# A change to a kernel

A Trainium2 kernel in raw Bass. Each change is traced through the code before it is run; then its result is given, and at the end why.

## The inputs

From the reference program:

~~~python
D_MODEL = 2048
BATCH = 1
SEQ = 256
DEPTH = 1
GRID_W = 64
N_MIXERS = 3
NORM_EPS = 1e-6
NEG_INF = -1e30
DA_HEADS = 8
DA_HEAD_DIM = 128
DA_WIDTH = DA_HEADS * 2 * DA_HEAD_DIM
DA_Q_BLOCK = 128
GLA_HEADS = 4
GLA_KEY_DIM = D_MODEL // 2
GLA_VAL_DIM = D_MODEL
GLA_DK = GLA_KEY_DIM // GLA_HEADS
GLA_DV = GLA_VAL_DIM // GLA_HEADS
GLA_GATE_RANK = 16
GLA_TAU = 16.0
GLA_CHUNK = 64
NA_HEADS = 64
NA_HEAD_DIM = 32
NA_WIDTH = NA_HEADS * NA_HEAD_DIM
NA_ROWS = 8
NA_COLS = 16
MOE_GROUPS = 4
MOE_EXPERTS_PER_GROUP = 8
MOE_EXPERTS = MOE_GROUPS * MOE_EXPERTS_PER_GROUP
MOE_TOP_K = 2
MOE_D_FF = 512
MOE_BLOCK = 128
kernel_name = "hybrid_diffattn_gla_natten_hmoe_encoder"
~~~

The reference program's inputs, by name, type and shape:

~~~text
x: float32 [1, 256, 2048]
c: float32 [1, 2048]
ada_w: float32 [1, 2048, 12288]
ada_b: float32 [1, 12288]
norm1_g: float32 [1, 2048]
norm2_g: float32 [1, 2048]
router_g_w: float32 [1, 2048, 4]
router_g_b: float32 [1, 4]
router_e_w: float32 [1, 2048, 32]
router_e_b: float32 [1, 32]
moe_w_gu: float32 [1, 32, 2048, 1024]
moe_w_d: float32 [1, 32, 512, 2048]
da_w_in: float32 [1, 2048, 6144]
da_w_out: float32 [1, 2048, 2048]
da_lam_q1: float32 [1, 128]
da_lam_k1: float32 [1, 128]
da_lam_q2: float32 [1, 128]
da_lam_k2: float32 [1, 128]
da_subln_g: float32 [1, 256]
gla_w_in: float32 [0, 2048, 6176]
gla_gate_w2_f: float32 [0, 16, 1024]
gla_gate_b_f: float32 [0, 1024]
gla_gate_w2_b: float32 [0, 16, 1024]
gla_gate_b_b: float32 [0, 1024]
gla_norm_g: float32 [0, 512]
gla_w_out: float32 [0, 2048, 2048]
na_w_in: float32 [0, 2048, 6144]
na_rpb: float32 [0, 64, 15, 31]
na_w_out: float32 [0, 2048, 2048]
final_g: float32 [2048]
~~~

## The kernel

This version passes the check below. Parts that the changes do not touch are left out, as marked.

~~~python
import math
from contextlib import ExitStack
import concourse.bass as bass
from concourse import mybir
P = 128
T = 256
TT = T // P
D = 2048
KT = D // P
HEADS, HD = 8, 128
VD = 2 * HD
EXPERTS, GROUPS, PER_GROUP = 32, 4, 8
FF = 512
FT = FF // P
SLOTS = 32
QUAD = 4
MAIN = EXPERTS // QUAD
EXTRA = 16
ITEMS = EXPERTS + EXTRA
# ... lines 20 to 30 left out
BIG = 1e30
class Chain:
    def __init__(self, engine, sem):
        self.engine, self.sem, self.base, self.n = engine, sem, 0, 0
    def link(self, ins):
        self.n += 1
        ins.then_inc(self.sem, 1)
        self.engine.wait_ge(self.sem, self.base + self.n)
    def start_loop(self, turn, per_turn):
        self.before, self.per_turn = self.base + self.n, per_turn
# ... lines 41 to 44 left out
def encoder_layer(nc, x, c, ada_w, ada_b, norm1_g, norm2_g, router_g_w, router_g_b, router_e_w, router_e_b,
# ... lines 46 to 48 left out
    ALU, ACT, AX = mybir.AluOpType, mybir.ActivationFunctionType, mybir.AxisListType
    X = AX.X
    ctx = ExitStack()
    with ctx:
# ... lines 53 to 64 left out
        before = sb("before", [P, P])
# ... lines 66 to 68 left out
        mod = sb("mod", [P, 96])
        a1 = sb("a1", [P, KT])
        a2 = sb("a2", [P, KT])
        silu_c = sb("silu_c", [P, KT])
        router_w = sb("router_w", [P, KT, GROUPS + EXPERTS])
        router_b = sb("router_b", [P, GROUPS + EXPERTS])
        slot_no = sb("slot_no", [P, SLOTS])
# ... lines 76 to 86 left out
        x_items = ada_ring[:, 2, :].rearrange("p (k s) -> p k s", k=KT)
        diag = ada_ring[:, 3, :].rearrange("p (k s) -> p k s", k=KT)
        gate1 = ada_ring[:, 2, :]
        def carve(start, *shape):
            n = math.prod(shape)
            v = arena[:, start:start + n]
            if len(shape) == 2:
                v = v.rearrange("p (a b) -> p a b", a=shape[0])
            if len(shape) == 3:
                v = v.rearrange("p (a b c) -> p a b c", a=shape[0], b=shape[1])
            return v
        q_t = carve(0, 2, 2, T)
        k_t = carve(1024, 2, 2, T)
        v_tok = carve(2048, 2, TT, VD)
        prob = carve(3072, TT, 2, T)
        prob_t = carve(4096, TT, TT, P)
        neg_dist = carve(4608, TT, T)
        o_norm = carve(5120, TT, VD)
        acc = carve(5632, 2, ADA_BLK)
        acc_more = carve(0, 2, ADA_BLK)
        acc_turn, acc_turn_last = region_a[:, 7 * ADA_BLK:], carve(4608, ADA_BLK)
        x_nat = held[:].rearrange("p (a d) -> p a d", a=TT)
        raw_vecs, raw_adab = o_norm[:, 0, 0:P], o_norm[:, 1, 0:P]
        raw_quads = carve(3072, RUN * P)
        o_items = carve(0, D)
        gate2 = carve(2048, D)
        sel = carve(4096, TT, QUAD, SLOTS)
        sel_w = carve(4352, TT, QUAD, SLOTS)
        sel_t = carve(4608, TT, P)
        hid_s = [carve(4864 + 128 * i, P) for i in range(4)]
        hid_t = carve(5376, FT, SLOTS)
        y_tmp = carve(5504, TT, T)
        rank1 = carve(6016, TT, ITEMS)
# ... lines 120 to 132 stand in the diff
        bias_part = arena[:, 6080:6116]
        extra_i = sb("extra_i", [P, EXTRA + 1], i32)
        psum = ctx.enter_context(nc.psum_tensor("psum", [P, 8, 512], f32))
        B_Q, B_K, B_V, B_S, B_AT, B_O, B_MOD = 0, 1, 2, 3, 5, 6, 7
        EARLY = ((0, 0), (0, 1), (1, 2), (0, 2), (1, 0), (1, 1))
        STEPS = ((0, 2), (2, 4), (4, 8), (8, 12), (12, 16))
        SHIFTED = (1, 2, 4, 6, 8)
# ... lines 140 to 146 stand in the diff
        PAIR_BANK = (B_AT, B_O, B_MOD, B_S)
        PAIR_AFTER = (3, 4, 4, 5)
        GATE1_BANK = (B_V, B_S, B_S + 1, B_MOD)
        B_G, B_GU, B_HT, B_D = 0, 4, 5, 6
        C_G, N1_G, F_G, SUB_G, LAM = 0, 16, 32, 48, 50
        QUAD_B, N2_QUAD = 2 * KT, 4 * KT
        SH1, SC1, G1, SH2, SC2, G2 = (KT * i for i in range(6))
        ssq, rstd = stat[:, 0:2], stat[:, 2:4]
        neg_max = stat[:, 4:8].rearrange("p (a b) -> p a b", a=2)
        den = stat[:, 8:12].rearrange("p (a b) -> p a b", a=2)
        rden = stat[:, 12:16].rearrange("p (a b) -> p a b", a=2)
        neg_lam = stat[:, 16:17]
        lam_tmp = stat[:, 17:21]
        osq, omid = stat[:, 21:23], stat[:, 23:25]
        ssq8 = stat[:, 26:42].rearrange("p (a b) -> p a b", a=2)
        w_loaded = [sem(f"w_loaded{i}") for i in range(RING)]
        spare_loaded = [sem(f"spare_loaded{i}") for i in range(len(SPARE))]
        half_loaded = sem("half_loaded")
        w_used = sem("w_used")
        early_loaded = [sem(f"early_loaded{i}") for i in range(6)]
        pair_loaded = [sem(f"pair_loaded{i}") for i in range(6)]
        early_done, part_done, part_kept, rest_done, rest_ready = map(
            sem, ("early_done", "part_done", "part_kept", "rest_done", "rest_ready"))
        ada_loaded = [sem(f"ada_loaded{i}") for i in range(ADA_CH)]
        ada_used = sem("ada_used")
        vecs_loaded, x_loaded, router_loaded, x_again = map(sem, ("vecs_loaded", "x_loaded", "router_loaded",
# ... lines 173 to 199 left out
        shifted, route_exp, assigned, ranked, tables_ready = map(
            sem, ("shifted", "route_exp", "assigned", "ranked", "tables_ready"))
        selw_ready, counted = sem("selw_ready"), sem("counted")
        sel_ready, selt_done, selt_copied, gathered, items_ready = map(
            sem, ("sel_ready", "selt_done", "selt_copied", "gathered", "items_ready"))
# ... lines 205 to 220 left out
        def early_cols(j):
            return slice(D * j, D * j + 2 * VD)
        def pair_cols(j):
            return slice(2 * VD + D * j, 4 * VD + D * j)
# ... lines 225 to 250 left out
        SECOND_GU, FIRST_DOWN, SECOND_DOWN = 4, 8, 10
        SCALED = 1024
        def last_block(q):
            s, at = moe_slot(None, SECOND_DOWN + q // 2), D * (q % 2)
            return ring[:, s, at:at + D].rearrange("p (k n) -> p k n", k=FT)
# ... lines 256 to 260 left out
        def load_spare(queue, i):
            m, j = SPARE[i]
            for half, dst in enumerate(spare_halves[i]):
                queue.dma_start(dst.rearrange("p (j x) -> p j x", j=1), w_gu(m)[:, j:j + 1, D * half:D * (half + 1)])\
# ... lines 265 to 280 left out
        def _(sp):
# ... lines 282 to 318 left out
            for kk in range(RUN):
                sp.dma_start(by_quad[:, kk, :, 0:GROUPS],
                             router_g_w[0].rearrange("(j p kk) n -> p kk j n", p=P, kk=RUN)[:, kk, :, :])\
                    .then_inc(router_loaded, 16)
                sp.dma_start(by_quad[:, kk, :, GROUPS:],
                             router_e_w[0].rearrange("(j p kk) n -> p kk j n", p=P, kk=RUN)[:, kk, :, :])\
                    .then_inc(router_loaded, 16)
            sp.dma_start(router_b[:, 0:GROUPS], router_g_b[0:1, :].to_broadcast([P, GROUPS])).then_inc(router_loaded, 16)
            sp.dma_start(router_b[:, GROUPS:],
                         router_e_b[0:1, :].to_broadcast([P, EXPERTS])).then_inc(router_loaded, 16)
# ... lines 329 to 340 left out
            def load_item(m, e, parts=range(RING), first=0):
                gu, dn = w_gu(e), w_d(e)
                for turn, j in enumerate(parts, first):
# ... lines 344 to 350 left out
                    elif j < 4:
# ... lines 352 to 367 left out
            with sp.If(extra_groups > 0):
                with sp.Fori(0, EXTRA // QUAD) as g:
                    with sp.If(g < extra_groups):
                        for j in range(QUAD):
                            e = sp.value_load(extra_i[0:1, bass.ds(g * QUAD + j, 1)], min_val=0, max_val=EXPERTS - 1)
# ... lines 373 to 375 left out
            with sp.Fori(QUAD, EXPERTS - 2) as e:
                load_item(extra_groups * QUAD + e, e)
            m = extra_groups * QUAD + (EXPERTS - 2)
            load_item(m, EXPERTS - 2, parts=range(4))
            load_item(m, EXPERTS - 1, parts=range(4), first=SECOND_GU)
            load_item(m, EXPERTS - 2, parts=(4, 5), first=FIRST_DOWN)
            dn = moe_w_d[0, EXPERTS - 1, :, :].rearrange("(j p kk) n -> p j kk n", p=P, kk=2)
            for q in range(4):
                sp.wait_ge(w_used, slot_free(m, SECOND_DOWN + q // 2))
                dst = last_block(q).rearrange("p (j kk) n -> p j kk n", kk=2)
                for j in range(2):
                    sp.dma_start(dst[:, j, :, :], dn[:, j, :, 512 * q:512 * (q + 1)]).then_inc(last_loaded[q], 16)
# ... lines 388 to 399 left out
        def _(gp):
# ... lines 401 to 408 left out
            nc.gpsimd.iota(slot_no[:], pattern=[[1, SLOTS]], base=1, channel_multiplier=0,
# ... lines 410 to 412 left out
            def load_ada(b, col, halves=False):
                for j in range(ADA_CH):
# ... lines 415 to 417 left out
                    dst = ada_ring[:, j, :].rearrange("p (k n) -> p k n", k=4)
                    for i in range(ADA_BLK // n):
                        gp.dma_start(dst[:, :, n * i:n * (i + 1)],
# ... lines 421 to 431 left out
            nc.gpsimd.tensor_tensor(diag, ident[:].unsqueeze(1).to_broadcast([P, KT, P]),
                                    mod[:, G1:G1 + KT].unsqueeze(2).to_broadcast([P, KT, P]), ALU.mult)\
# ... lines 434 to 436 left out
            nc.gpsimd.tensor_tensor(diag, ident[:].unsqueeze(1).to_broadcast([P, KT, P]),
                                    mod[:, G2:G2 + KT].unsqueeze(2).to_broadcast([P, KT, P]), ALU.mult)\
                .then_inc(diag_ready, 1)
            gp.wait_ge(gate_spread, 8)
            nc.gpsimd.tensor_tensor(diag, ident[:].unsqueeze(1).to_broadcast([P, KT, P]),
                                    vcols[:, F_G:F_G + KT].unsqueeze(2).to_broadcast([P, KT, P]), ALU.mult)\
# ... lines 443 to 445 left out
            for q in range(3):
                cols = slice(512 * q, 512 * (q + 1))
                gp.wait_ge(y_added, extra_groups * 8 + (8 * (MAIN - 1) + TT * q + TT))
                nc.gpsimd.tensor_tensor(x_res[:, :, cols], y_acc[:, :, cols],
                                        final_gain[:, cols].unsqueeze(1).to_broadcast([P, TT, 512]), ALU.mult)\
                    .then_inc(part_gained, 1)
        @block.tensor
        def _(pe):
# ... lines 454 to 486 left out
            for r in range(8):
# ... lines 488 to 491 left out
                for k in (2 * r, 2 * r + 1):
                    for a in range(TT):
                        at = (k % 2) * T + a * P
                        last = nc.tensor.transpose(psum[:, r % 4, at:at + P], x_tok[:, a, P * k:P * (k + 1)], ident[:])
                last.then_inc(x_transposed, 1)
            def scores(h, par):
                if h < 2:
                    pe.wait_ge(qkv_ready, 3 * h + 3)
                elif h < 4:
# ... lines 501 to 512 left out
            def transpose_probs(h):
# ... lines 514 to 517 left out
                for a in range(TT):
                    pe.wait_ge(a_ready, h * 2 + (a + 1))
                    for kk in range(TT):
                        at = (TT * a + kk) * P
                        last = nc.tensor.transpose(psum[:, B_AT, at:at + P], prob[:, a, 0, P * kk:P * (kk + 1)],
# ... lines 523 to 535 left out
            def transpose_out(h):
                for a in range(TT):
                    pe.wait_ge(o_normed, h * 2 + (a + 1))
                    for half in range(2):
                        at = half * T + a * P
                        last = nc.tensor.transpose(psum[:, B_AT, at:at + P], o_norm[:, a, P * half:P * (half + 1)],
# ... lines 542 to 712 left out
            def transpose_x1(ch):
# ... lines 714 to 716 left out
                for k in range(2):
                    for a in range(TT):
                        at = k * T + a * P
                        last = nc.tensor.transpose(psum[:, ch % 2, at:at + P], x_res[:, a, P * (2 * ch + k):P * (2 * ch + k + 1)],
                                                   ident[:])
                last.then_inc(x1_transposed, 1)
            def transpose_last(a):
                pe.wait_ge(x1_ready, PAIR + 2 * a + 2)
                pe.wait_ge(x1_copied, PAIR - 1 + a)
                for k in range(4):
                    cols = slice(P * (2 * PAIR + k), P * (2 * PAIR + k + 1))
# ... lines 728 to 789 left out
            for _ in range(KEEP_WARM):
                mm(psum[:, B_GU, 0:T], ident[:], x_res[:, 0, 0:T], start=True, stop=True)
            pe.wait_ge(assigned, 1)
            mm(psum[:, B_HT, 0:32], before[:], chosen[:, 0, :], start=True, stop=True)
            mm(psum[:, B_HT, 32:64], before[:], chosen[:, 1, :], start=True, stop=False)
            mm(psum[:, B_HT, 32:64], ones[:], chosen[:, 0, :], start=False, stop=True).then_inc(ranked, 1)
            mm(psum[:, B_D + 1, 0:32], ones[:], chosen[:, 0, :], start=True, stop=False)
            mm(psum[:, B_D + 1, 0:32], ones[:], chosen[:, 1, :], start=False, stop=True).then_inc(counted, 1)
            def moe_group(g, first=False, tail=False):
                pe.wait_ge(sel_ready, g + 1)
                if not first:
                    pe.wait_ge(y_added, g * 8)
                def gather(q):
                    for kk in range(4):
                        for a in range(TT):
                            k = 4 * q + kk
                            last = mm(psum[:, B_G + q, P * kk:P * (kk + 1)], x_res[:, a, P * k:P * (k + 1)],
                                      sel[:, a, :, :].rearrange("p a b -> p (a b)"), start=a == 0, stop=a == TT - 1)
                    last.then_inc(gathered, 1)
                def last_two():
                    m = g * QUAD + 2
                    for i, turn in ((2, 0), (3, SECOND_GU)):
                        for j in range(4):
# ... lines 813 to 816 left out
                            for kk in range(4):
                                k = 4 * j + kk
                                w = hidden_tiles(ring[:, s, 2 * FF * kk:2 * FF * (kk + 1)])
                                for n in range(4):
                                    last = mm(psum[32 * n:32 * n + 32, B_GU, 0:256].rearrange("p (a b) -> p a b", a=2),
                                              x_items[:, k, SLOTS * i:SLOTS * (i + 1)], w[:, :, n // 2, n % 2, :],
# ... lines 823 to 846 left out
                        pe.wait_ge(last_loaded[q], 32)
                        for k in range(FT):
                            for n in range(4):
                                last = mm(psum[32 * n:32 * n + 32, B_D + (q + 1) % 2, 0:P], hid_t2[:, k, :],
                                          last_block(q)[:, k, P * n:P * (n + 1)], start=k == 0, stop=k == FT - 1)
                        last.then_inc(last_d, 1)
                    def add(q):
                        pe.wait_ge(last_o, 4 * (q + 1))
                        for a in range(TT):
                            p = TT * q + a
                            if p >= 4:
                                pe.wait_ge(y_added, g * 8 + (p - 3))
                            mm(psum[:, B_G + p % 4, :], sel_t[:, a, :], o_items[:, 512 * q:512 * (q + 1)],
                               start=True, stop=True).then_inc(y_done, 1)
                    products(0)
                    products(1)
                    add(0)
                    products(2)
                    add(1)
                    products(3)
                    add(2)
                    add(3)
                gather(0)
                for i in range(2 if tail else QUAD):
                    m = g * QUAD + i
                    for j in range(4):
# ... lines 873 to 879 stand in the diff
                        else:
                            pe.wait_ge(w_loaded[s], moe_loads(m, j) * 16)
                        if halved:
                            pe.wait_ge(half_loaded, 16)
                        if i == 0:
                            pe.wait_ge(items_ready, g * 4 + (j + 1))
                        if j == 0 and not (first and i == 0):
                            pe.wait_ge(hid_ready, m)
                        for kk in range(4):
                            k = 4 * j + kk
                            row = half_home if halved and kk < 2 else ring[:, s, :]
                            w = hidden_tiles(row[:, 2 * FF * kk:2 * FF * (kk + 1)])
                            for n in range(4):
                                last = mm(psum[32 * n:32 * n + 32, B_GU, 0:256].rearrange("p (a b) -> p a b", a=2),
                                          x_items[:, k, SLOTS * i:SLOTS * (i + 1)],
                                          w[:, :, n // 2, n % 2, :] if spare is None else spare_gu(spare, kk, n),
# ... lines 896 to 901 stand in the diff
                        if not first:
                            pe.wait_ge(ht_copied, g * QUAD)
                        for a in range(TT):
                            last = nc.tensor.transpose(psum[:, B_HT, P * a:P * (a + 1)],
                                                       sel_w[:, a, :, :].rearrange("p a b -> p (a b)"), ident[:])
                        last.then_inc(selt_done, 1)
                    pe.wait_ge(hid_ready, m + 1)
                    if i == 0:
                        pe.wait_ge(selt_copied, g + 1)
                    nc.tensor.transpose(psum[:, B_HT, 0:P], hid_s[3], ident[:]).then_inc(ht_done, 1)
                    pe.wait_ge(ht_copied, m + 1)
                    if not (first and i < 2):
                        pe.wait_ge(o_ready, m * 4 - 4)
                    for j in (4, 5):
                        s = moe_slot(m, j)
                        w = ring[:, s, :].rearrange("p (k n f) -> p k n f", k=2, n=4)
                        pe.wait_ge(w_loaded[s], moe_loads(m, j) * 16)
                        for kk in range(2):
                            k = 2 * (j - 4) + kk
                            for n in range(4):
                                last = mm(psum[32 * n:32 * n + 32, B_D + i % 2, :], hid_t[:, k, :], w[:, kk, n, :],
                                          start=k == 0, stop=k == FT - 1)
                        last.then_inc(w_used, 1)
                    if first and i in (1, 2):
                        if i == 2:
                            pe.wait_ge(gate_ready, 8)
                        pe.wait_ge(diag_ready, i + 1)
                        for n in range(4):
                            spread_diag(n, B_G + n)
                if first:
# ... lines 932 to 935 left out
                for a in range(TT):
                    for n in range(4):
                        if first:
# ... lines 939 to 943 left out
                        mm(psum[:, B_G + n, :], sel_t[:, a, :], o_items[:, 512 * n:512 * (n + 1)],
                           start=True, stop=True).then_inc(y_done, 1)
            moe_group(0, first=True)
# ... lines 947 to 958 left out
        def _(act):
# ... lines 960 to 979 left out
            def copy_qkv(h, par, j):
                dst = (q_t, k_t, v_tok)[j][:, par, :, :].rearrange("p a b -> p (a b)")
# ... lines 982 to 984 left out
                elif n < 5:
# ... lines 986 to 988 left out
                A(dst, psum[:, B_Q + j if n is None else EARLY_BANK[n], :], ACT.Copy,
# ... lines 990 to 1023 left out
            def modulate(s):
                act.wait_ge(a1_ready, s + 1)
                act.wait_ge(mod_ready, SHIFTED[s])
                for k in range(*STEPS[s]):
                    A(h_t[:, k, :], h_t[:, k, :], ACT.Identity, scale=a1[:, k:k + 1],
                      bias=mod[:, SH1 + k:SH1 + k + 1]).then_inc(h_ready, 1)
# ... lines 1030 to 1082 left out
            for j in range(4):
                for a in range(TT):
                    cols = slice(512 * j, 512 * (j + 1))
# ... lines 1086 to 1117 left out
            def keep_spread(vec, first_spread, by_quads):
                for n in range(4):
                    act.wait_ge(gate_spread, first_spread + n)
                    dst, src = vec[:, 512 * n:512 * (n + 1)], psum[:, B_G + n, :]
                    if by_quads:
                        dst, src = by_feature(dst), by_tile(src)
                    A(dst, src, ACT.Copy).then_inc(gate_ready, 1)
            def moe_group(g, first=False, tail=False):
                for i in range(QUAD):
# ... lines 1127 to 1136 left out
                    dst = hid_t2 if tail and i == 3 else hid_t
                    A(dst.rearrange("p a b -> p (a b)"), psum[:, B_HT, 0:P], ACT.Copy).then_inc(ht_copied, 1)
                    if first and i == 1:
# ... lines 1140 to 1143 left out
                    if first and i == 2:
                        keep_spread(final_gain, 9, False)
            moe_group(0, first=True)
# ... lines 1147 to 1173 left out
        def _(dve):
# ... lines 1175 to 1197 left out
            def ada_chunk(b, par, j):
# ... lines 1199 to 1202 left out
                for kk in range(4):
                    k = 4 * j + kk
                    w = ada_ring[:, j, ADA_BLK * kk:ADA_BLK * (kk + 1)]
                    if k == 0:
                        ins = v.tensor_scalar(acc_b, w, silu_c[:, k:k + 1], None, ALU.mult)
                    else:
                        ins = v.scalar_tensor_tensor(out=acc_b, in0=w, scalar=silu_c[:, k:k + 1],
                                                     in1=acc_b, op0=ALU.mult, op1=ALU.add)
                    if kk < 3:
                        step.link(ins)
                ins.then_inc(ada_used, 1)
                dve.wait_ge(ada_used, b * ADA_CH + (j + 1))
            def keep_mod(b, par, col):
                dve.wait_ge(mod_summed, b + 1)
                v.tensor_tensor(mod[:, bass.ds(col, 4)], psum[:, B_MOD, 4 * par:4 * par + 4],
                                quads[:, bass.ds(col - QUAD_B, 4)], ALU.add).then_inc(mod_ready, 1)
            def keep_first(b):
                def by_vec(t, at):
                    return t[:, 0:2 * KT].rearrange("p (s k) -> p s k", s=2)[:, :, at]
                src = psum[:, B_MOD, 4 * (b % 2):4 * (b % 2) + 4]
                dve.wait_ge(mod_summed, b + 1)
                if b < 2:
                    at = slice(2 * b, 2 * b + 2)
                    v.tensor_tensor(by_vec(mod, at), src.rearrange("p (s k) -> p s k", s=2), by_vec(adab, at), ALU.add)\
                        .then_inc(mod_ready, 1)
                else:
                    at = slice(4 * (b // 2), 4 * (b // 2) + 4)
                    vec = SH1 if b % 2 else SC1
                    v.tensor_tensor(mod[:, vec + at.start:vec + at.stop], src, adab[:, vec + at.start:vec + at.stop],
                                    ALU.add).then_inc(mod_ready, 1)
# ... lines 1233 to 1235 left out
                v.scalar_tensor_tensor(out=a1[:, at], in0=mod[:, SC1 + at.start:SC1 + at.stop], scalar=1.0,
                                       in1=vcols[:, N1_G + at.start:N1_G + at.stop],
                                       op0=ALU.add, op1=ALU.mult).then_inc(a1_ready, 1)
# ... lines 1239 to 1241 left out
            v.tensor_scalar(rstd, ssq, 1.0 / D, EPS, ALU.mult, ALU.add).then_inc(x_mean, 1)
# ... lines 1243 to 1255 left out
            for n in range(3):
                at = slice(1024 * n, 1024 * (n + 1))
                step.link(v.tensor_tensor(region_a[:, 512:3584][:, at], region_a[:, 512:3584][:, at], held[:, at], ALU.add))
            def add_bias(h):
                step.link(v.tensor_scalar(neg_dist, neg_dist, 0.5, None, ALU.mult))
                for a in range(TT):
# ... lines 1262 to 1264 left out
                    v.tensor_tensor(prob[:, a, :, :], psum[:, B_S + a, :].rearrange("p (i k) -> p i k", i=2),
                                    neg_dist[:, a:a + 1, :].to_broadcast([P, 2, T]), ALU.add).then_inc(s_read, 1)
                    dve.wait_ge(s_read, h * 2 + (a + 1))
                    v.reduce_max(neg_max[:, a, :], prob[:, a, :, :], X, negate=True).then_inc(max_ready, 1)
            def combine(h):
                for a in range(TT):
# ... lines 1271 to 1274 left out
                    v.scalar_tensor_tensor(out=prob[:, a, 0, :], in0=prob[:, a, 1, :], scalar=rden[:, a, 1:2],
                                           in1=prob[:, a, 0, :], op0=ALU.mult, op1=ALU.add).then_inc(a_ready, 1)
            def out_rstd(h):
                dve.wait_ge(o_squared, h * 2 + 2)
                v.tensor_scalar(omid, osq, 1.0 / VD, EPS, ALU.mult, ALU.add).then_inc(o_mean, 1)
                dve.wait_ge(o_root, h + 1)
                v.reciprocal(omid, omid).then_inc(o_rstd, 1)
            def chunks(first, n):
                for at in range(first, first + n):
                    ada_chunk(at // ADA_CH, at // ADA_CH % 2, at % ADA_CH)
                    if at % ADA_CH == ADA_CH - 1 and at // ADA_CH > 8:
                        b = at // ADA_CH - 1
                        keep_mod(b, b % 2, 4 * b)
            def keep_rest(h, j):
# ... lines 1289 to 1292 left out
                dst = (q_t, k_t, v_tok)[j][:, h % 2, :, :].rearrange("p a b -> p (a b)")
                v.scalar_tensor_tensor(out=dst, in0=psum[:, B_Q + j, :], scalar=HD ** -0.5 if j == 0 else 1.0,
                                       in1=part0(h - 2, j), op0=ALU.mult, op1=ALU.add).then_inc(rest_ready, 1)
            def head(h, first, ahead=4):
                add_bias(h - 1)
                combine(h - 1)
                chunks(first, 8)
                out_rstd(h - 1)
                chunks(first + 8, ahead)
# ... lines 1302 to 1332 left out
            out_rstd(HEADS - 1)
            ada_chunk(23, 1, 3)
            dve.wait_ge(mod_ready, 23)
            step.link(v.scalar_tensor_tensor(out=a2[:], in0=mod[:, SC2:SC2 + KT], scalar=1.0,
                                             in1=quads[:, N2_QUAD:N2_QUAD + KT], op0=ALU.add, op1=ALU.mult))
            dve.wait_ge(router_loaded, 160)
            v.tensor_tensor(router_wa, router_w[:], a2[:].unsqueeze(2).to_broadcast([P, KT, 36]), ALU.mult)\
                .then_inc(router_scaled, 1)
            keep_mod(23, 1, 92)
            step.link(v.tensor_tensor(bias_parts, router_w[:], mod[:, SH2:SH2 + KT].unsqueeze(2).to_broadcast([P, KT, 36]),
                                      ALU.mult))
            v.reduce_sum(bias_part, bias_parts.rearrange("p k n -> p n k"), X).then_inc(bias_parted, 1)
            dve.wait_ge(bias_parted, 1)
            dve.wait_ge(gate_ready, 4)
            dve.wait_ge(x_turned, 4 * TT)
            for ch in range(PAIR):
                cols = slice(VD * ch, VD * (ch + 1))
                dve.wait_ge(w_used, QKV_CH + ch + 1)
                if ch:
                    dve.wait_ge(x1_ready, ch)
                v.tensor_tensor(y_tmp, psum[:, OUT_BANK[ch], :].rearrange("p (a n) -> p a n", a=TT),
                                gate1[:, cols].unsqueeze(1).to_broadcast([P, TT, VD]), ALU.mult).then_inc(y_read, 1)
                dve.wait_ge(y_read, ch + 1)
                for a in range(TT):
                    x1 = out_chunk(x_res[:, a, :], ch)
                    ins = v.tensor_tensor(x1, x1, by_feature(y_tmp[:, a, :]), ALU.add)
                ins.then_inc(x1_ready, 1)
# ... lines 1360 to 1366 stand in the diff
                    dve.wait_ge(pair_done, i + 1)
                else:
                    dve.wait_ge(w_used, QKV_CH + ch + 1)
                dve.wait_ge(x1_ready, PAIR + i)
                v.tensor_tensor(y_tmp[:, a, :], psum[:, PAIR_BANK[i], 0:VD], gate1[:, cols], ALU.mult).then_inc(y_read, 1)
                dve.wait_ge(y_read, PAIR + i + 1)
                x1 = out_chunk(x_res[:, a, :], ch)
                v.tensor_tensor(x1, x1, by_feature(y_tmp[:, a, :]), ALU.add).then_inc(x1_ready, 1)
            dve.wait_ge(x1_squared, OUT_CH * TT)
            step.link(v.reduce_sum(ssq, ssq8, X))
            v.tensor_scalar(rstd, ssq, 1.0 / D, EPS, ALU.mult, ALU.add).then_inc(x1_mean, 1)
            dve.wait_ge(x1_root, 1)
            step.link(v.reciprocal(rstd, rstd))
            dve.wait_ge(logits_added, OUT_CH)
            for a in range(TT):
                step.link(v.scalar_tensor_tensor(out=logits[:, a, :], in0=psum[:, B_LOGIT, 36 * a:36 * (a + 1)],
                                                 scalar=rstd[:, a:a + 1], in1=router_b[:], op0=ALU.mult,
                                                 op1=ALU.add))
            lg = logits[:, :, 0:GROUPS]
            def first_max(hot, src, n, top, back, got):
                shape = [P, TT, n]
                step.link(v.reduce_max(top, src, X))
                step.link(v.tensor_tensor(hot, src, top.unsqueeze(2).to_broadcast(shape), ALU.is_equal))
# ... lines 1390 to 1419 stand in the diff
                                             in1=chosen, op0=ALU.add, op1=ALU.mult))
            n_over, counts, first, upto = rt_n
            def weigh():
                dve.wait_ge(counted, 1)
                step.link(v.tensor_copy(counts, psum[:, B_D + 1, 0:32]))
                dve.wait_ge(route_exp, 2)
                step.link(v.reduce_sum(r_top, rt_exp_in, X))
                step.link(v.reciprocal(r_top, r_top))
                step.link(v.tensor_scalar_add(r_got, rt_gap, 1.0))
# ... lines 1429 to 1438 stand in the diff
                    step.link(v.scalar_tensor_tensor(out=n_over, in0=counts, scalar=float(SLOTS * k), in1=n_over,
                                                     op0=ALU.is_gt, op1=ALU.add))
                src, dst = n_over, upto
                for sh in (1, 2, 4, 8, 16):
                    step.link(v.tensor_copy(dst[:, 0:sh], src[:, 0:sh]))
                    step.link(v.tensor_tensor(dst[:, sh:], src[:, sh:], src[:, 0:EXPERTS - sh], ALU.add))
                    src, dst = dst, (first if dst is upto else upto)
                assert src is upto
                step.link(v.tensor_tensor(first, upto, n_over, ALU.subtract))
                own, tmp = over
                wide = [P, EXTRA, EXPERTS]
                step.link(v.tensor_scalar_add(item_no, slot_no[:, 0:EXTRA], -1.0))
                step.link(v.tensor_tensor(own, item_no.unsqueeze(2).to_broadcast(wide),
                                          first.unsqueeze(1).to_broadcast(wide), ALU.is_ge))
                step.link(v.tensor_tensor(tmp, item_no.unsqueeze(2).to_broadcast(wide),
                                          upto.unsqueeze(1).to_broadcast(wide), ALU.is_lt))
                step.link(v.tensor_tensor(own, own, tmp, ALU.mult))
                def pick(dst, table):
                    step.link(v.tensor_tensor(tmp, own, table.unsqueeze(1).to_broadcast(wide), ALU.mult))
                    step.link(v.reduce_sum(dst, tmp, X))
                pick(item_a, first)
                step.link(v.tensor_tensor(item_a, slot_no[:, 0:EXTRA], item_a, ALU.subtract))
                for a in range(TT):
                    pick(item_b, rank1[:, a, 0:EXPERTS])
                    step.link(v.scalar_tensor_tensor(out=rank1[:, a, EXPERTS:], in0=item_a, scalar=-float(SLOTS),
                                                     in1=item_b, op0=ALU.mult, op1=ALU.add))
                    pick(weight[:, a, EXPERTS:], weight[:, a, 0:EXPERTS])
                step.link(v.tensor_scalar_add(first, slot_no[:], -1.0))
                pick(item_b, first)
                step.link(v.tensor_copy(extra_i[:, 0:EXTRA], item_b))
                step.link(v.tensor_scalar(item_a[:, 0:4], item_no[:, 0:4], float(QUAD), upto[:, EXPERTS - 1:EXPERTS],
                                          ALU.mult, ALU.is_lt))
                step.link(v.reduce_sum(item_b[:, 0:1], item_a[:, 0:4], X))
                v.tensor_copy(extra_i[:, EXTRA:EXTRA + 1], item_b[:, 0:1]).then_inc(tables_ready, 1)
                dve.wait_ge(tables_ready, 1)
            def moe_group(g, tab, first_group=False, tail=False):
                wide4 = [P, QUAD, SLOTS]
                for a in range(TT):
                    r = rank1[:, a, bass.ds(tab * QUAD, QUAD)]
                    step.link(v.tensor_tensor(sel_w[:, a, :, :], slot_no[:].unsqueeze(1).to_broadcast(wide4),
                                              r.unsqueeze(2).to_broadcast(wide4), ALU.is_equal))
                for a in range(TT):
                    ins = v.tensor_scalar(sel[:, a, :, :], sel_w[:, a, :, :], rstd[:, a:a + 1], None, ALU.mult)
                    if a < TT - 1:
                        step.link(ins)
# ... lines 1484 to 1497 stand in the diff
                    w = weight[:, a, bass.ds(tab * QUAD, QUAD)]
                    ins = v.tensor_tensor(sel_w[:, a, :, :], sel_w[:, a, :, :], w.unsqueeze(2).to_broadcast(wide4),
                                          ALU.mult)
                    if a < TT - 1:
                        step.link(ins)
                ins.then_inc(selw_ready, 1)
                def keep_last(q):
                    dve.wait_ge(last_d, q + 1)
                    for n in range(4):
                        rows, cols = slice(32 * n, 32 * n + 32), slice(512 * q + P * n, 512 * q + P * (n + 1))
                        v.tensor_tensor(o_items[96:P, cols], psum[rows, B_D + (q + 1) % 2, 0:P], gate2[rows, cols],
                                        ALU.mult).then_inc(last_o, 1)
                def add_last(q):
                    for a in range(TT):
                        p = TT * q + a
                        cols = slice(512 * q, 512 * (q + 1))
                        dve.wait_ge(y_done, g * 8 + (p + 1))
                        v.tensor_tensor(y_acc[:, a, cols], y_acc[:, a, cols], psum[:, B_G + p % 4, :], ALU.add)\
                            .then_inc(y_added, 1)
                for i in range(QUAD):
                    m = g * QUAD + i
                    dve.wait_ge(gate_exp, m + 1)
                    step.link(v.tensor_scalar_add(hid_s[1], hid_s[0], 1.0))
                    step.link(v.reciprocal(hid_s[2], hid_s[1]))
                    step.link(v.tensor_tensor(hid_s[1], hid_s[2], psum[:, B_GU, 0:P], ALU.mult))
                    v.tensor_tensor(hid_s[3], hid_s[1], psum[:, B_GU, P:2 * P], ALU.mult).then_inc(hid_ready, 1)
# ... lines 1524 to 1530 left out
                    for n in range(4):
                        cols = slice(512 * n, 512 * (n + 1))
# ... lines 1533 to 1537 left out
                    if first_group and i == 2:
                        plan_further_items()
                if tail:
                    keep_last(0)
                    keep_last(1)
                    add_last(0)
                    keep_last(2)
                    add_last(1)
                    keep_last(3)
                    add_last(2)
                    add_last(3)
                    return
                if first_group:
                    dve.wait_ge(gate_ready, 12)
                    dve.wait_ge(o_ready, 4 * QUAD)
                    for n in range(4):
                        cols = slice(512 * n, 512 * (n + 1))
                        v.tensor_tensor(o_items[:, cols], o_items[:, cols], gate2[:, cols], ALU.mult)\
                            .then_inc(o_gated, 1)
                    dve.wait_ge(y_started, 1)
                for a in range(TT):
                    for n in range(4):
                        at = 4 * a + n
                        cols = slice(512 * n, 512 * (n + 1))
                        dve.wait_ge(y_done, g * 8 + (at + 1))
                        v.tensor_tensor(y_acc[:, a, cols], y_acc[:, a, cols], psum[:, B_G + n, :], ALU.add)\
                            .then_inc(y_added, 1)
# ... lines 1565 to 1571 stand in the diff
                    with dve.If(g < extra_groups):
                        step.start_loop(g, per_group)
                        moe_group(g + 1, g + MAIN)
                    dve.end_ifs()
            dve.end_ifs()
            step.end_loop(0)
            with dve.Fori(1, MAIN - 1) as g:
                step.start_loop(extra_groups + (g - 1), per_group)
                moe_group(extra_groups + g, g)
            step.end_loop(0)
            step.start_loop(extra_groups + (MAIN - 2), per_group)
            moe_group(extra_groups + (MAIN - 1), MAIN - 1, tail=True)
            dve.wait_ge(part_squared, 4 * TT)
            v.reduce_sum(ssq, ssq8[:, :, 0:4], X).then_inc(x2_ready, 1)
            dve.wait_ge(x2_ready, 1)
            v.tensor_scalar(rstd, ssq, 1.0 / D, EPS, ALU.mult, ALU.add).then_inc(x2_mean, 1)
            dve.wait_ge(x2_root, 1)
            v.reciprocal(rstd, rstd).then_inc(fin_step, 1)
            dve.wait_ge(fin_step, 1)
            dve.wait_ge(part_gained, 3)
            v.tensor_scalar(x_res[:, 0, 0:SCALED], x_res[:, 0, 0:SCALED], rstd[:, 0:1], None, ALU.mult).then_inc(out_ready, 1)
            for a in range(TT):
                v.scalar_tensor_tensor(out=x_res[:, a, 1536:], in0=y_acc[:, a, 1536:], scalar=rstd[:, a:a + 1],
                                       in1=final_gain[:, 1536:], op0=ALU.mult, op1=ALU.mult).then_inc(out_ready, 1)
_INS = ['x', 'c', 'ada_w', 'ada_b', 'norm1_g', 'norm2_g', 'router_g_w', 'router_g_b', 'router_e_w', 'router_e_b',
        'moe_w_gu', 'moe_w_d', 'da_w_in', 'da_w_out', 'da_lam_q1', 'da_lam_k1', 'da_lam_q2', 'da_lam_k2',
        'da_subln_g', 'final_g']
# ... lines 1599 to 1613 left out
~~~

## The check

Each version is built for the chip and then run in the instruction-level simulator with its race detector on. The run must end, and the outputs must be finite and agree with the reference within bounds. A version can fail by a data race, a semaphore race, a deadlock, NaN or inf, wrong values, a read of memory that it has not written, or a refusal by the build. The simulator fills memory that was never written with NaN and refuses most reads of bytes that still belong to an earlier tile.

## Change 1, to the kernel above

~~~diff
--- before.py
+++ after.py
@@ -120,13 +120,12 @@
         weight = carve(6112, TT, ITEMS)
         rt = carve(6208, 448)
         logits = rt[:, 0:72].rearrange("p (a n) -> p a n", a=TT)
-        by_group = rt[:, 72:136].rearrange("p (a n) -> p a n", a=TT * GROUPS)
+        e_log = rt[:, 72:136].rearrange("p (a n) -> p a n", a=TT)
         chosen = rt[:, 136:200].rearrange("p (a n) -> p a n", a=TT)
-        e_log, e_log2, e_hot1, e_hot2 = (rt[:, 200 + 16 * i:216 + 16 * i].rearrange("p (a n) -> p a n", a=TT)
-                                         for i in range(4))
+        e_hot1, e_hot2 = (rt[:, at:at + 64].rearrange("p (a n) -> p a n", a=TT) for at in (200, 362))
         g_hot, rt_exp_in = (rt[:, 264 + 8 * i:272 + 8 * i].rearrange("p (a n) -> p a n", a=TT) for i in range(2))
         r_top, r_got, r_e1, r_e2, rt_gap = (rt[:, 280 + 2 * i:282 + 2 * i] for i in range(5))
-        back8 = rt[:, 290:298]
+        back = carve(4608, EXPERTS)
         rt_n = [rt[:, 298 + 32 * i:330 + 32 * i] for i in range(4)]
         item_no, item_a, item_b = rt[:, 0:16], rt[:, 16:32], rt[:, 32:48]
         bias_parts = arena[:, 5504:6080].rearrange("p (k n) -> p k n", k=KT)
@@ -140,7 +139,7 @@
         HALF_CH = CH // 2
         EARLY_BANK = (B_Q, B_K, B_S + 1, B_V, B_AT, B_O)
         B_LOGIT = 2
-        KEEP_WARM = 14
+        KEEP_WARM = 8
         OUT_BANK = (B_Q, B_K, B_AT, B_O, B_S, B_S + 1, B_AT, B_O)
         PAIR = OUT_CH - 2
         PAIR_ORDER = ((0, PAIR), (0, PAIR + 1), (1, PAIR), (1, PAIR + 1))
@@ -873,7 +872,7 @@
                         s = moe_slot(m, j)
                         spare = SPARE.index((i, j)) if first and (i, j) in SPARE else None
                         halved = first and (i, j) == HALF_SPARE
-                        if i == 0 and j < 3:
+                        if i == 0 and j < 3 and (j or not first):
                             gather(j + 1)
                         if spare is not None:
                             pe.wait_ge(spare_loaded[spare], 32)
@@ -896,6 +895,8 @@
                                           start=k == 0, stop=k == KT - 1)
                         if j < 3:
                             last.then_inc(w_used, 1)
+                        if first and i == 0 and j == 0:
+                            gather(1)
                     last.then_inc(w_used, 1)
                     if i == 0:
                         pe.wait_ge(selw_ready, g + 1)
@@ -1360,7 +1361,7 @@
                 if ch == 2:
                     dve.wait_ge(bias_spread, 1)
                     step.link(v.tensor_tensor(router_b[:], router_b[:], psum[:, B_MOD, 0:36], ALU.add))
-            step.link(v.tensor_scalar(back8, slot_no[:, 0:8], -1.0, 9.0, ALU.mult, ALU.add))
+            step.link(v.tensor_scalar(back, slot_no[:, 0:EXPERTS], -1.0, EXPERTS + 1.0, ALU.mult, ALU.add))
             for i, (a, ch) in enumerate(PAIR_ORDER):
                 cols = slice(VD * ch, VD * (ch + 1))
                 if a == 0:
@@ -1390,30 +1391,19 @@
                 step.link(v.tensor_tensor(hot, hot, back.unsqueeze(1).to_broadcast(shape), ALU.mult))
                 step.link(v.reduce_max(got, hot, X))
                 step.link(v.tensor_tensor(hot, hot, got.unsqueeze(2).to_broadcast(shape), ALU.is_equal))
-            first_max(g_hot, lg, GROUPS, r_top, back8[:, 4:8], r_got)
+            first_max(g_hot, lg, GROUPS, r_top, back[:, EXPERTS - GROUPS:], r_got)
+            step.link(v.tensor_scalar(g_hot, g_hot, BIG, -BIG, ALU.mult, ALU.add))
+            step.link(v.tensor_tensor(e_log.rearrange("p a (g e) -> p a g e", g=GROUPS),
+                                      logits[:, :, GROUPS:].rearrange("p a (g e) -> p a g e", g=GROUPS),
+                                      g_hot.unsqueeze(3).to_broadcast([P, TT, GROUPS, PER_GROUP]), ALU.add))
+            first_max(e_hot1, e_log, EXPERTS, r_e1, back, r_got)
+            step.link(v.scalar_tensor_tensor(out=e_log, in0=e_hot1, scalar=-BIG, in1=e_log, op0=ALU.mult, op1=ALU.add))
+            first_max(e_hot2, e_log, EXPERTS, r_e2, back, r_got)
+            v.tensor_tensor(chosen, e_hot1, e_hot2, ALU.add).then_inc(assigned, 1)
+            dve.wait_ge(assigned, 1)
             v.tensor_tensor(rt_exp_in, lg, r_top.unsqueeze(2).to_broadcast([P, TT, GROUPS]), ALU.subtract)\
                 .then_inc(shifted, 1)
-            for a in range(TT):
-                part = by_group[:, GROUPS * a:GROUPS * (a + 1), :]
-                step.link(v.tensor_tensor(part, logits[:, a, GROUPS:].rearrange("p (g e) -> p g e", g=GROUPS),
-                                          g_hot[:, a, :].unsqueeze(2).to_broadcast([P, GROUPS, PER_GROUP]),
-                                          ALU.mult))
-                step.link(v.reduce_sum(e_log[:, a, :], part.rearrange("p g e -> p e g"), X))
-            first_max(e_hot1, e_log, PER_GROUP, r_e1, back8, r_got)
-            step.link(v.scalar_tensor_tensor(out=e_log2, in0=e_hot1, scalar=-BIG, in1=e_log, op0=ALU.mult,
-                                             op1=ALU.add))
-            first_max(e_hot2, e_log2, PER_GROUP, r_e2, back8, r_got)
             v.tensor_tensor(rt_gap, r_e2, r_e1, ALU.subtract).then_inc(shifted, 1)
-            step.link(v.tensor_tensor(e_log, e_hot1, e_hot2, ALU.add))
-            def outer(dst, per_expert):
-                for a in range(TT):
-                    ins = v.tensor_tensor(dst[:, a, :].rearrange("p (g e) -> p g e", g=GROUPS),
-                                          g_hot[:, a, :].unsqueeze(2).to_broadcast([P, GROUPS, PER_GROUP]),
-                                          per_expert[:, a:a + 1, :].to_broadcast([P, GROUPS, PER_GROUP]), ALU.mult)
-                    if a < TT - 1:
-                        step.link(ins)
-                return ins
-            outer(chosen, e_log).then_inc(assigned, 1)
             dve.wait_ge(ranked, 1)
             step.link(v.scalar_tensor_tensor(out=rank1[:, :, 0:EXPERTS],
                                              in0=psum[:, B_HT, 0:64].rearrange("p (a n) -> p a n", a=TT), scalar=1.0,
@@ -1429,10 +1419,9 @@
                 step.link(v.reciprocal(r_got, r_got))
                 step.link(v.tensor_tensor(r_e1, r_top, r_got, ALU.mult))
                 step.link(v.tensor_tensor(r_e2, r_e1, rt_gap, ALU.mult))
-                step.link(v.tensor_tensor(e_hot1, e_hot1, r_e1.unsqueeze(2).to_broadcast([P, TT, PER_GROUP]), ALU.mult))
-                step.link(v.tensor_tensor(e_hot2, e_hot2, r_e2.unsqueeze(2).to_broadcast([P, TT, PER_GROUP]), ALU.mult))
-                step.link(v.tensor_tensor(e_hot1, e_hot1, e_hot2, ALU.add))
-                step.link(outer(weight[:, :, 0:EXPERTS], e_hot1))
+                step.link(v.tensor_tensor(e_hot1, e_hot1, r_e1.unsqueeze(2).to_broadcast([P, TT, EXPERTS]), ALU.mult))
+                step.link(v.tensor_tensor(e_hot2, e_hot2, r_e2.unsqueeze(2).to_broadcast([P, TT, EXPERTS]), ALU.mult))
+                step.link(v.tensor_tensor(weight[:, :, 0:EXPERTS], e_hot1, e_hot2, ALU.add))
             def plan_further_items():
                 step.link(v.tensor_scalar(n_over, counts, float(SLOTS), None, ALU.is_gt))
                 for k in range(2, T // SLOTS):
@@ -1484,14 +1473,12 @@
                 ins.then_inc(sel_ready, 1)
                 dve.wait_ge(sel_ready, g + 1)
                 for q in range(4):
-                    ks = slice(4 * q, 4 * q + 4)
                     dve.wait_ge(gathered, g * 4 + (q + 1))
-                    step.link(v.tensor_tensor(x_items[:, ks, :],
-                                              psum[:, B_G + q, :].rearrange("p (k s) -> p k s", k=4),
-                                              a2[:, ks].unsqueeze(2).to_broadcast([P, 4, P]), ALU.mult))
-                    v.tensor_tensor(x_items[:, ks, :], x_items[:, ks, :],
-                                    mod[:, SH2 + 4 * q:SH2 + 4 * q + 4].unsqueeze(2).to_broadcast([P, 4, P]), ALU.add)\
-                        .then_inc(items_ready, 1)
+                    for kk in range(4):
+                        k = 4 * q + kk
+                        ins = v.tensor_scalar(x_items[:, k, :], psum[:, B_G + q, P * kk:P * (kk + 1)], a2[:, k:k + 1],
+                                              mod[:, SH2 + k:SH2 + k + 1], ALU.mult, ALU.add)
+                    ins.then_inc(items_ready, 1)
                 if first_group:
                     weigh()
                 for a in range(TT):
@@ -1565,7 +1552,7 @@
                 dve.wait_ge(y_added, g * 8 + 8)
                 v.memset(stat[:, 42:43], 0.0)
             moe_group(0, 0, first_group=True)
-            per_group = TT + (TT - 1) + 4 + (TT - 1) + 3 * QUAD
+            per_group = TT + (TT - 1) + (TT - 1) + 3 * QUAD
             extra_groups = dve.value_load(extra_i[0:1, EXTRA:EXTRA + 1], min_val=0, max_val=EXTRA // QUAD)
             with dve.If(extra_groups > 0):
                 with dve.Fori(0, EXTRA // QUAD) as g:
~~~

### Trace

1. The hunks, in order.
   - Layout: `by_group` and `e_log2` go. `e_log` becomes rt 72:136, `e_hot1` 200:264 and `e_hot2` 362:426, each [P,2,32]. `back8` is replaced by `back`, arena 4608:4640.
   - `KEEP_WARM` goes from 14 to 8 (matmuls into bank 4).
   - PE: in the first group, `gather(1)` (bank 1, `gathered`) moves behind the j=0 hidden matmuls.
   - DVE: `back` is filled from all 32 slot numbers.
   - Routing: expert selection runs over 32 masked logits; `assigned` moves before both `shifted` increments; `outer` goes.
   - `weigh`: 32-wide products, with the sum going straight into `weight`.
   - Items: two linked operations per q become four `tensor_scalar` per q, with `items_ready` on the last.
   - `per_group` loses its term 4.

2. Layout of rt (arena 6208:6656). The occupied ranges are logits 0:72, `e_log` 72:136, `chosen` 136:200, `e_hot1` 200:264, `g_hot` 264:272, `rt_exp_in` 272:280, five pairs 280:290, and `rt_n` 298:330, 330:362, 362:394, 394:426. `e_hot2` therefore shares bytes with `rt_n[2]` and `rt_n[3]`, which are `first` and `upto`. Does either get written while `e_hot2` is live? Of the `rt_n` ranges, `weigh` writes only `counts` = `rt_n[1]` (330:362) before it reads `e_hot2`. `upto` and `first` are written in `plan_further_items`, called at `if first_group and i == 2`, after `weigh`. Every `weigh` operation is linked, so the last read of `e_hot2` is complete by then. `counts` at 330:362 stays outside `e_hot2`. The overlap closes.

3. `back` in arena 4608:4640. The printed sharers are `neg_dist` (4608:5120), `acc_turn_last` and `sel_t` (4608:4864). `neg_dist` is last read in `add_bias`, before this point on DVE, with `dve.wait_ge(s_read, ...)` after each read. `acc_turn_last` serves the modulation sums; `keep_mod(23, 1, 92)` waits `mod_summed` for 24 and comes earlier than the fill. `sel_t` is copied after `selt_done`, which PE reaches only after `selw_ready`; that follows all routing, and each `first_max` read of `back` is linked. `sel` and `sel_w` end at 4608 and `hid_s` begins at 4864. `y_tmp` is 5504:6016, so the pair steps after the fill miss `back`. The definitions of `router_wa`, the x1 transpose destination and `over` are left out; no printed line places them on 4608:4640.

4. Values of `back`. `slot_no` is 1..32 (`base=1`), so `-slot + 33` gives 32..1. For groups, `back[:, 28:]` is 4,3,2,1, the same numbers as the old `back8[:, 4:8]`. For experts 32..1 picks the lowest index on a tie. `slot_no` has exactly SLOTS = 32 columns, so `0:EXPERTS` is in bounds.

5. Masking. `g_hot * BIG - BIG` gives exactly 0 for the chosen group (the same fp32 constant subtracted from itself) and -1e30 elsewhere. Adding it leaves the eight in-group logits intact and makes the others -1e30. After the first `first_max`, `e_hot1 * -BIG + e_log` sends only the winner to about -1e30. Seven ordinary values remain, so the second maximum lies in the group. No value reaches -2e30 and nothing overflows. Does anything still need the one-hot `g_hot`? Its former users, the multiply and `outer`, are both removed. `r_top` survives, because the expert calls write `r_e1` or `r_e2` and `r_got`.

6. Shapes. The masked add has `e_log` as [P,2,4,8], logits with steps 36, 8, 1, and `g_hot` with steps 4, 1, 0. That is three free dimensions beyond the partition. The Trainium skill's page on DVE scalar operands describes the `s3s3d3_tt` layout as three 3-D patterns, and the SBUF page takes partitions from dim 0 with a separate channel count. Three element dimensions are read here as fitting; the page does not spell out that the count excludes the partition, so a small build risk stays. All steps remain inside a partition. `to_broadcast([P, TT, n])` elsewhere has two free dimensions.

7. Routing order. The `chosen` write increments `assigned`, and both PE and DVE wait for 1. Then `rt_exp_in` raises `shifted` to 1 and `rt_gap` raises it to 2, in the old order of meanings. Both inputs of `rt_gap` are linked. Could DVE need ACT before `assigned`? Between the group maximum and `assigned` only DVE links are waited for, so no cycle appears. The `rank1` operation reads `chosen` after `wait_ge(assigned, 1)` and PSUM after `ranked`. `weigh` overwrites `r_top` after `route_exp` 2, which depends on both `shifted` steps, so the read of the old `r_top` is complete.

8. `weigh`. `r_e1` and `r_e2`, [P,2], broadcast over 32 columns. The one-hots become w1 and w2 and their sum lands in `weight[:, :, 0:32]`, row step 48. Group expansion is already contained in the 32-wide one-hots. `chosen` was the sum before scaling and lives at 136:200, so scaling `e_hot1` does not touch it. The last addition is linked before the `sel_w` multiply reads `weight`.

9. PE order, first group.
   - `gather(0)` raises `gathered` to 1. At i=0, j=0 the condition `(j or not first)` is false; PE waits `items_ready` 1, which DVE supplies from `gathered` 1 alone.
   - The j=0 matmuls follow, then `w_used`, then `gather(1)` raises `gathered` to 2.
   - At j=1 `gather(2)` gives 3, then PE waits `items_ready` 2. At j=2 `gather(3)` gives 4 and PE waits 3. At j=3 PE waits 4.
   - Each bank 0..3 is gathered once, and DVE finds 1,2,3,4 in order. Later groups evaluate the condition as before.
   
   The load waits at j=0 depend on DMA, not on `gathered` 2. `gather` has its own local `last`, so the `w_used` increment behind the loop still lands on a hidden matmul.

10. Does `gather(1)` disturb the open accumulation? The hidden sums sit in bank 4 with `start=k == 0` long issued; `gather(1)` opens bank 1. The PSUM page confines the clear to the written bank and quadrants, so the bank-4 bits stay. DVE reads bank q after `gathered` q+1 while PE works in bank 4 or a later bank; no collision follows. The eight warm matmuls, each with start and stop, leave nothing that is read.

11. Items. Each `tensor_scalar` takes [P,128] from PSUM with fp32 pointer scalars `a2[:, k:k+1]` and `mod[:, SH2+k:...]`. One PSUM tensor input and two scalars of one dtype are legal. The result is gathered*a2 + shift, the old formula. The scalars were written long before; `a2` is linked, and `bias_parts` already reads the same `mod` columns.
   
   Only the fourth operation increments. Are the first three complete when PE sees it? All four run on DVE, whose queue the PSUM page calls strict FIFO, and the fourth follows them through the same pipeline, with the flush described on the VectorE page. That page's stale-read warning concerns a following DVE reader of fresh output; none of these reads another's output. The consumer is PE behind the semaphore. The printed x1 pair has the same form, with `ins.then_inc(x1_ready, 1)` after two writes.
   
   Old x_items readers are PE matmuls preceding `gather(0)` in PE order, and matmuls complete in program order.

12. Chain count per looped group: `sel_w` 2, `sel` 1, items now 0, weight multiply 1, hidden 3*4 = 12, total 16. The new expression gives 2 + 1 + 1 + 12 = 16. The old one had 4 more, one for each removed item link. The first group counts its links through `n` at build time, so its changed routing count needs no constant.

13. Weighing. No step ends in a fault. The riskiest new access is `e_hot2` over `first`/`upto`, closed by `if first_group and i == 2: plan_further_items()` behind the linked `weigh`. Next come the four item writes under one increment, and `back` against unprinted arena users. The forecast is a pass.

Verdict before the run: it passes the check (chance of passing: 87 in 100).

### Result

The version passed the check. It also gave the right result on a Trainium2 chip.

## Why change 1 passed

A near version failed with a data race:

~~~text
PsumBankConflict: PSUM bank conflict (core 0): PE WRITE(psum) and the earlier DVE READ(psum) both use PSUM bank 1, partitions 0-31, and nothing orders them: the earlier instruction is DVE instruction #629 and engine PE is only synchronized with DVE instructions through #625.
[cut]
~~~

From that version to this one:

~~~diff
--- before.py
+++ after.py
@@ -873,7 +873,5 @@
                         spare = SPARE.index((i, j)) if first and (i, j) in SPARE else None
                         halved = first and (i, j) == HALF_SPARE
-                        if i == 0 and first and j:
-                            gather(j + 1) if j < 3 else None
-                        elif i == 0 and j < 3:
+                        if i == 0 and j < 3 and (j or not first):
                             gather(j + 1)
                         if spare is not None:
~~~

The easiest place to break is the moved `gather(1)`. In the first group it is now issued behind the j=0 hidden matmuls by `if first and i == 0 and j == 0:`. It must therefore be suppressed in its old place, and `if i == 0 and j < 3 and (j or not first):` does that: at j=0 with `first` the condition is false. Each of banks 0 to 3 is then gathered once, and `gathered` 1 to 4 matches DVE's waits.

In the near version j=0 fell to `elif i == 0 and j < 3:`, so `gather(1)` ran there as well as behind the matmuls. The first copy raised `gathered` to 2 and released DVE's q=1 reads of bank 1. PE had waited only for `items_ready` 1 when the second copy rewrote bank 1. The message fits: DVE READ #629 on bank 1, with PE synchronized only through #625. The likely pair is the second `gather(1)` against the fourth `tensor_scalar` of q=1, four ids after q=0's incrementing one.

The deciding rule, from the message and the code, is that a PE write to a bank must be ordered after DVE's reads of it. The PSUM page of the Trainium skill also asks for semaphore guards by bank and quadrant. The near version on a chip: not run.

The trace in hindsight. The forecast was right. Step 9 decided it: "Each bank 0..3 is gathered once", with `gathered` 1,2,3,4 and `items_ready` waits 1,2,3,4, all of which recount. Step 12 recounts too: 2+1+1+12 = 16 against 20 before. Step 1 is wrong in one detail: of the two old item operations per q only the first was linked, and the second carried `items_ready`, as the four removed links in step 12 imply. Step 3 rested partly on left-out lines (`router_wa`, `over`, the x1 transpose destination), and step 6 on a guess about the dimension limit. The run settles that the build accepts the masked add. It also reports no conflict on `back`. Step 13 ranked the `e_hot2` overlap as riskiest, while the near run failed at the gather.

To carry over. When an instruction group is moved behind another and guarded by a condition, evaluate the old site's condition for the moved case: a second issue into the same PSUM bank can meet a reader that the first issue already released.
